# A change to a kernel

A Trainium2 kernel in raw Bass for eight cores. Each change is traced through the code before it is run; then its result is given, and at the end why.

## The inputs

From the reference program:

~~~python
D_MODEL = 1024
BATCH = 8
SEQ = 2048
DEPTH = 1
DEC_BATCH = 128
DEC_SEQ = 1
PAST_LEN = 16384
MIX = D_MODEL
POOL_WIDTH = MIX // 2
POOL_WINDOWS = (2, 4, 8, 16)
POOL_GROUPS = len(POOL_WINDOWS)
POOL_GROUP_W = POOL_WIDTH // POOL_GROUPS
POOL_HIST = max(POOL_WINDOWS) - 1
CONV_CH = MIX - POOL_WIDTH
CONV_K = 31
CONV_HIST = CONV_K - 1
IN_COLS = POOL_WIDTH + 2 * CONV_CH
N_MEM = 256
MEM_HEADS = 4
MEM_HEAD_DIM = D_MODEL // MEM_HEADS
D_FF = -(-8 * D_MODEL // (3 * 256)) * 256
EPS = 1e-6
def setup_inputs(seed: int = 0) -> dict:
    key = jax.random.key(seed)
    ks = jax.random.split(key, 32)
    f32 = jnp.float32
    def nrm(k, shape, scale=1.0):
        return jax.random.normal(k, shape, f32) * scale
    def gain(k, shape):
        return 1.0 + 0.05 * jax.random.normal(k, shape, f32)
    return {
        "x_prompt": nrm(ks[0], (BATCH, SEQ, D_MODEL)),
        "x_sample": nrm(ks[1], (DEC_BATCH, DEC_SEQ, D_MODEL)),
        "mem_prompt": nrm(ks[2], (BATCH, N_MEM, D_MODEL)),
        "state_pool": nrm(ks[3], (DEPTH, DEC_BATCH, POOL_HIST, POOL_WIDTH)),
        "state_conv": nrm(ks[4], (DEPTH, DEC_BATCH, CONV_HIST, CONV_CH), 0.5),
        "cache_mem_k": nrm(ks[5], (DEPTH, DEC_BATCH, N_MEM, MEM_HEADS, MEM_HEAD_DIM)),
        "cache_mem_v": nrm(ks[6], (DEPTH, DEC_BATCH, N_MEM, MEM_HEADS, MEM_HEAD_DIM)),
        "g_mix": gain(ks[7], (DEPTH, D_MODEL)),
        "w_in": nrm(ks[8], (DEPTH, D_MODEL, IN_COLS), D_MODEL ** -0.5),
        "pool_map_w": nrm(ks[9], (DEPTH, POOL_GROUPS, POOL_GROUP_W, POOL_GROUP_W), POOL_GROUP_W ** -0.5),
        "pool_map_b": nrm(ks[10], (DEPTH, POOL_WIDTH), 0.02),
        "pool_scale": gain(ks[11], (DEPTH, POOL_WIDTH)),
        "conv_dw_w": nrm(ks[12], (DEPTH, CONV_K, CONV_CH), CONV_K ** -0.5),
        "conv_dw_b": nrm(ks[13], (DEPTH, CONV_CH), 0.02),
        "conv_ln_g": gain(ks[14], (DEPTH, CONV_CH)),
        "conv_ln_b": nrm(ks[15], (DEPTH, CONV_CH), 0.02),
        "w_out": nrm(ks[16], (DEPTH, MIX, D_MODEL), MIX ** -0.5),
        "g_attn": gain(ks[17], (DEPTH, D_MODEL)),
        "g_mem": gain(ks[18], (DEPTH, D_MODEL)),
        "w_q": nrm(ks[19], (DEPTH, D_MODEL, D_MODEL), D_MODEL ** -0.5),
        "w_k": nrm(ks[20], (DEPTH, D_MODEL, D_MODEL), D_MODEL ** -0.5),
        "w_v": nrm(ks[21], (DEPTH, D_MODEL, D_MODEL), D_MODEL ** -0.5),
        "w_o": nrm(ks[22], (DEPTH, D_MODEL, D_MODEL), D_MODEL ** -0.5),
        "g_ffn": gain(ks[23], (DEPTH, D_MODEL)),
        "w_gate": nrm(ks[24], (DEPTH, D_MODEL, D_FF), D_MODEL ** -0.5),
        "w_up": nrm(ks[25], (DEPTH, D_MODEL, D_FF), D_MODEL ** -0.5),
        "w_down": nrm(ks[26], (DEPTH, D_FF, D_MODEL), D_FF ** -0.5),
        "g_final": gain(ks[27], (D_MODEL,)),
    }
~~~

## The kernel

This version passes the check below. Parts that the changes do not touch are left out, as marked.

~~~python
from contextlib import ExitStack
import numpy as np
import concourse.bass as bass
import concourse.mybir as mybir
from concourse.bass_utils import run_bass_kernel_spmd
F32 = mybir.dt.float32
BF16 = mybir.dt.bfloat16
AF = mybir.ActivationFunctionType
ALU = mybir.AluOpType
AX = mybir.AxisListType
D = 1024
SEQ = 2048
NS = 16
NMEM = 256
# ... lines 15 to 20 left out
TILES = ((0, 264), (264, 264), (528, 512), (1040, 512), (1552, 512))
X_TILES = ((0, 528), (528, 512), (1040, 512), (1552, 512))
QT = ((0, 1), (2,), (3,), (4,))
# ... lines 24 to 30 left out
C_GMIX, C_GATT, C_GFFN, C_GMEM, C_GFIN = 0, 8, 16, 24, 32
C_PB, C_PS, C_CB, C_LG, C_LB = 40, 44, 48, 52, 56
# ... lines 33 to 51 left out
class Signals:
# ... lines 53 to 57 left out
    def up(self, name, *key, by=1):
        stage = STAGE.get(name, name)
        if stage not in self.sem:
            self.sem[stage] = self.es.enter_context(self.nc.semaphore(stage))
        self.count[stage] = self.count.get(stage, 0) + by
        self.value[(name,) + key] = self.sem[stage], self.count[stage]
        return self.sem[stage], by
    def dma(self, name, *key):
        return self.up(name, *key, by=16)
    def at(self, *key):
        return (None, 1) if self.counting else self.value[key]
# ... lines 69 to 84 left out
        return b, old
def hcol(t):
    return 16 if t == 4 else TILES[t][0]
def norm_cols(key):
    if key[0] == "mem":
        return 0, NMEM
# ... lines 91 to 97 stand in the diff
TILE_STEPS = [(bk, t) for bk in range(NBK) for t in FFN_TILES]
GATES = [(0, 0), (1, 0), (0, 1), (1, 1), (0, 2), (1, 2), (0, 3), (1, 3)] + [(t, j) for t in (2, 3, 4) for j in range(4)]
WIN_AT = (0, 0, 1, 1)
SCORES_AT = [[], [], [], [], [0], [1], [], [2], [3, 4], [5], [6], [7], [8, 9], [10], [11, 12], [13, 14]]
# ... lines 102 to 108 stand in the diff
    return {("n4", 3): 1, ("n4", 4): 3, ("n4", 0): 1, ("mem", 0): 2}.get(key, 0)
def finals_on_gpsimd(t):
    return t in (3, 4)
def acc_before(key):
    before = [k for k in NORMS[:NORMS.index(key)] if acc_of(k) == acc_of(key)]
# ... lines 114 to 117 left out
def build_program():
# ... lines 119 to 124 left out
    mem_d = din("mem", [128, 8, NMEM])
# ... lines 126 to 147 left out
    with ExitStack() as es:
# ... lines 149 to 156 left out
        XT = [buf(32 * c, 32 * n, F32, "p (k t) -> p k t", k=8) for c, n in X_TILES]
        H = buf(66048, 33024, BF16, "p (k t) -> p k t", k=8)
# ... lines 159 to 165 left out
        F = 103168
# ... lines 167 to 179 left out
        mnt = H[:, 4:8, 1552:2064].rearrange("p i (j m) -> p i j m", j=2)
# ... lines 181 to 183 left out
        mem = buf(F + 32768, 8192, F32, "p (k m) -> p k m", k=8)
# ... lines 185 to 224 left out
        def xs(k, c0, n):
            i = max(0, c0 - NS) // 512
            o = c0 - X_TILES[i][0]
            return XT[i][:, k, o:o + n]
        epsc = con[:, C_EPS:C_EPS + 1]
        def col(c, n=1):
            return con[:, c:c + n]
# ... lines 232 to 245 left out
        def tensor_program(e, S):
# ... lines 247 to 259 left out
            def norm_sum(key):
                n = norm_cols(key)[1]
                b = bank_for("lnv", *key)
                e.wait_ge(*S.at(adder(key), *key, 7))
                e.matmul(out=bank(b)[:, 0:n], lhsT=onesf, rhs=acc[acc_of(key)][:, 0:n], start=True, stop=True).then_inc(
                    *S.up("sum", *key))
# ... lines 266 to 274 left out
            def token_sums(at):
                key = ("n2", at)
# ... lines 277 to 282 left out
            def w_in_pair(t, j):
                n, h0 = TILES[t][1], hcol(t)
                rhs = [H[:, k, h0:h0 + n] for k in range(8)]
                if t == 0:
                    e.wait_ge(*S.at("w_in%d" % j))
                b = bank_for("glu", t, j)
                for k in range(8):
                    if j == 0 and t != 1:
                        e.wait_ge(*S.at("h", "n1", t, k))
                    i = e.matmul(out=bank(b)[:, 0:n], lhsT=w_in[:, 2 * j, k, :], rhs=rhs[k], start=(k == 0), stop=(k == 7))
                i.then_inc(*S.up("v_ps", t, j))
                b = bank_for("gr" if late(t) else "sig", t, j)
                group(bank(b)[:, 0:n], [(w_in[:, 2 * j + 1, k, :], rhs[k]) for k in range(8)]).then_inc(*S.up("g_ps", t, j))
            def w_in_a(t):
                n, h0 = TILES[t][1], hcol(t)
                for j in range(4):
                    if t == 0 and j % 2 == 0:
                        e.wait_ge(*S.at("w_in%d" % (4 + j // 2)))
                    b = bank_for("a_dv" if late(t) else "a_sb", t, j)
                    group(bank(b)[:, 0:n], [(w_in[:, 8 + j, k, :], H[:, k, h0:h0 + n]) for k in range(8)]).then_inc(
                        *S.up("a_ps", t, j))
            def pool_map(q):
                for t in QT[q]:
                    n, h0 = TILES[t][1], hcol(t)
                    for g in range(4):
# ... lines 308 to 312 left out
                        e.wait_ge(*S.at("pooled", q, g))
                        e.matmul(out=bank(b)[:, 0:n], lhsT=wmap[:, g, :], rhs=H[:, g, h0:h0 + n], start=True,
# ... lines 315 to 326 left out
            def ln_sums(t):
                n, h0 = TILES[t][1], hcol(t)
                b = bank_for("ln_mean", t)
                if t == 0:
                    e.wait_ge(*S.at("cys_cast"))
                e.wait_ge(*S.at("cyv", t, 3))
                group(bank(b)[:, 0:n], [(ones, H[:, 4 + c, h0:h0 + n]) for c in range(4)]).then_inc(*S.up("ln_ps", t, 0))
                b = bank_for("ln_var", t)
                e.wait_ge(*S.at("lsq", t, 3))
                group(bank(b)[:, 0:n], [(ones, sqc[:, c, 0:n]) for c in range(4)]).then_inc(*S.up("ln_ps", t, 1))
# ... lines 337 to 347 left out
            def memory_rows(js, w, name, ready):
                for j in js:
                    if j % 2 == 0 and name == "k":
                        e.wait_ge(*S.at("w_k%d" % (j // 2)))
                    if j == 0:
                        if name == "v":
                            e.wait_ge(*S.at(ready))
                        e.wait_ge(*S.at("h", "mem", 0, 7))
# ... lines 356 to 379 left out
            def scores(n):
# ... lines 381 to 385 left out
                for half in range(2):
                    b = bank_for("ex", n, 2 * half + 1)
                    group(bank(b), [(H[:, k, unit_cols(n)], M[:, k, half * 512:(half + 1) * 512]) for k in range(8)]).then_inc(
# ... lines 389 to 441 left out
            def sample_out():
                b = bank_for("xs")
                e.wait_ge(*S.at("oT"))
                for d in range(8):
                    i = group(small(b)[:, d, :], [(w_o[:, i8, d * 128:(d + 1) * 128],
                                                   oT[:, i8 % 2, 32 * (i8 // 2):32 * (i8 // 2) + 16]) for i8 in range(8)])
                i.then_inc(*S.up("xs_ps"))
# ... lines 449 to 456 stand in the diff
            w_in_a(0)
            w_in_a(1)
            w_in_pair(2, 0)
            w_in_pair(2, 1)
            norm_sum(("n1", 2))
# ... lines 462 to 477 stand in the diff
            w_out_part(0, range(8))
            w_out_part(1, range(8))
            ln_sums(2)
            norm_sum(("n1", 4))
            w_in_a(3)
            pool_map(1)
            w_in_pair(4, 0)
            w_in_pair(4, 1)
            conv(2)
            w_in_pair(4, 2)
            w_in_pair(4, 3)
            ln_sums(3)
# ... lines 490 to 497 left out
            ln_sums(4)
# ... lines 499 to 537 left out
            def gate_up(bk, t, j):
# ... lines 539 to 541 left out
                if j == 0 and bk == 0:
                    e.wait_ge(*S.at("h", "n3", t, 7))
                b = bank_for("silu", bk, t, j)
                group(bank(b)[:, 0:n], [(wg[bk % 2][j][:, k, :], H[:, k, c0:c0 + n]) for k in range(8)]).then_inc(
                    *S.up("gate_ps", bk, t, j))
                b = bank_for("inter", bk, t, j)
                group(bank(b)[:, 0:n], [(wu[bk % 2][j][:, k, :], H[:, k, c0:c0 + n]) for k in range(8)]).then_inc(
# ... lines 549 to 558 left out
            for bk, (j0, nj) in enumerate(BLOCKS):
                for t in FFN_TILES:
                    for j in range(nj):
# ... lines 562 to 575 left out
                        if bk == 0 and t == 4 and j == 0:
                            norm_sum(("n3", 1))
                        if bk == 0:
# ... lines 579 to 586 left out
                            if t == 1 and j == 2:
                                norm_sum(("n3", 0))
# ... lines 589 to 592 left out
        def scalar_program(e, S):
            def squares(key, k0, k1, ready):
                c0, n = norm_cols(key)
                for k in range(k0, k1):
                    if k == 0:
                        for r in ready:
                            e.wait_ge(*S.at(*r))
                    if k >= 2:
                        e.wait_ge(*S.at(adder(key), *key, max(k - 2, 1)))
                    elif key in NORM_BEFORE:
# ... lines 603 to 608 stand in the diff
                if key[0] == "n1" and late(key[1]):
                    r = late_scale[key[1]]
                    if key[1] == 2:
                        s = s.rearrange("p (i x) -> p i x", i=2)
                e.wait_ge(*S.at("sum", *key))
                e.activation(out=r, in_=s, func=AF.Ln, scale=1.0 / D, bias=epsc).then_inc(
                    *S.up("lnv", *key))
                e.wait_ge(*S.at("lnv", *key))
                e.activation(out=r, in_=r, func=AF.Exp, scale=-0.5).then_inc(*S.up("rstd", *key))
            def gains(t, ks):
                c0, n = TILES[t]
                for k in ks:
                    x = xs(k, c0, n)
                    e.wait_ge(*S.at("sq", "n4", t, k))
                    e.activation(out=x, in_=x, func=AF.Copy, scale=col(C_GFIN + k)).then_inc(*S.up("gained", t, k))
            def sigmoid(t, j):
                n = TILES[t][1]
                i = GATES.index((t, j))
                if late(t):
                    e.wait_ge(*S.at("gr", t, j))
                    e.activation(out=sg[:, i % 2, 0:n], in_=sg[:, i % 2, 0:n], func=AF.Sigmoid).then_inc(*S.up("sig", t, j))
                else:
                    e.wait_ge(*S.at("g_ps", t, j))
                    e.wait_ge(*S.at("glu", *GATES[i - 2]))
                    e.activation(out=sg[:, i % 2, 0:n], in_=bank(B_("sig", t, j))[:, 0:n], func=AF.Sigmoid).then_inc(
                        *S.up("sig", t, j))
            def a_copies(t):
                c0, n, o = PROMPT[t]
                for j in range(4):
                    e.wait_ge(*S.at("a_ps", t, j))
                    src = bank(B_("a_sb", t, j))
                    if j == 0:
                        e.wait_ge(*S.at("a_halo", Q_OF[t]))
                    e.activation(out=a[:, j, 15 + o:15 + o + n], in_=src[:, c0:c0 + n], func=AF.Copy).then_inc(
                        *S.up("a_sb", t, j))
            def conv_copy(q, cs=range(4)):
                for c in cs:
                    e.wait_ge(*S.at("conv_ps", q, c))
                    src = bank(B_("cyv", QT[q][-1], c))
# ... lines 648 to 650 left out
                    for t in QT[q]:
# ... lines 652 to 655 left out
                        e.activation(out=cy[:, c, y0:y0 + n], in_=src[:, o:o + n], func=AF.Identity, bias=col(C_CB + c)).then_inc(
                            *S.up("cyv", t, c))
            def conv_sample():
                e.wait_ge(*S.at("cyp"))
                e.activation(out=cy[:, :, 0:NS], in_=cyp, func=AF.Copy).then_inc(*S.up("cy_sample"))
                e.activation(out=H[:, 4:8, 0:NS], in_=cyp, func=AF.Copy).then_inc(*S.up("cys_cast"))
# ... lines 662 to 670 left out
            def ln_rstd(t):
# ... lines 672 to 674 left out
                e.activation(out=r, in_=r, func=AF.Ln, bias=epsc, scale=1.0).then_inc(*S.up("ln_ln", t))
                e.wait_ge(*S.at("ln_ln", t))
                e.activation(out=r, in_=r, func=AF.Exp, scale=-0.5).then_inc(*S.up("ln_rstd", t))
            def ln_silu(t):
                n, y0, h0 = TILES[t][1], 264 * (t == 1), hcol(t)
                for c in range(4):
                    e.wait_ge(*S.at("ln_y", t, c))
                    e.activation(out=H[:, 4 + c, h0:h0 + n], in_=cy[:, c, y0:y0 + n], func=AF.Silu, scale=col(C_LG + c),
                                 bias=col(C_LB + c)).then_inc(*S.up("mixb", t, c))
            def mapped(t):
                n, h0 = TILES[t][1], hcol(t)
                for g in range(4):
# ... lines 687 to 689 left out
                    e.activation(out=H[:, g, h0:h0 + n], in_=bank(B_("pm", t, g))[:, 0:n], func=AF.Identity,
                                 scale=col(C_PS + g), bias=pbs[:, g:g + 1]).then_inc(*S.up("pm", t, g))
            def memory_copy(js, name, stage):
                for j in js:
                    e.wait_ge(*S.at(name + "_ps", j))
                    e.activation(out=stage[j], in_=bank(B_(name + "_st", j))[:, 0:256], func=AF.Copy).then_inc(
                        *S.up(name + "_st", j))
            def token_rstd(at):
                r = rs16[:, 4 * at:4 * at + 4]
                e.wait_ge(*S.at("tsum", at))
                e.activation(out=r, in_=bank(B_("tln", at))[:, 0:4], func=AF.Ln, scale=1.0 / D, bias=epsc).then_inc(
                    *S.up("tln", at))
                e.wait_ge(*S.at("tln", at))
                e.activation(out=r, in_=r, func=AF.Exp, scale=-0.5, bias=col(C_L16)).then_inc(*S.up("trs", at))
            def exps(n):
# ... lines 705 to 709 left out
                for h in range(4):
                    e.activation(out=pr[p_slot(n)][:, h * 256:(h + 1) * 256],
                                 in_=bank(B_("ex", n, h // 2 * 2 + 1))[:, (h % 2) * 256:(h % 2) * 256 + 256], func=AF.Exp,
                                 scale=rs16[:, n:n + 1], bias=stat[:, n % 3, 1, h:h + 1],
                                 accum_out=stat[:, n % 3, 2, h:h + 1]).then_inc(*S.up("ex", n, h))
            def turned(n):
# ... lines 716 to 719 left out
                e.activation(out=pT[:, :, 128 * u:128 * u + 128], in_=bank16(B_("pT", n)), func=AF.Copy).then_inc(*S.up("pT", n))
# ... lines 721 to 723 left out
            squares(("n1", 0), 0, 4, [("x0a",)])
            e.wait_ge(*S.at("x0b"))
            squares(("n1", 0), 4, 8, [])
            squares(("n1", 1), 0, 4, [])
            norm_rstd(("n1", 0))
            squares(("n1", 1), 4, 8, [])
            norm_rstd(("n1", 1))
            sigmoid(0, 0)
            sigmoid(1, 0)
            sigmoid(0, 1)
# ... lines 734 to 767 stand in the diff
            conv_copy(1, (2, 3))
            ln_squares(2)
            squares(("n1", 4), 0, 8, [("x3a",), ("x3b",)])
            ln_rstd(2)
            norm_rstd(("n1", 4))
# ... lines 773 to 775 left out
            sigmoid(4, 0)
            sigmoid(4, 1)
            conv_copy(2)
            ln_squares(3)
            sigmoid(4, 2)
            sigmoid(4, 3)
            e.wait_ge(*S.at("xo", 0, 7))
            e.activation(out=ss[:, 0:8, :], in_=xs(slice(0, 8), 0, NS), func=AF.Square).then_inc(*S.up("s_sq"))
# ... lines 784 to 787 left out
            squares(("n2", 0), 0, 8, [("xo", 2, 7)])
            e.wait_ge(*S.at("s_sum"))
            e.activation(out=ss[:, 9, :], in_=bank(B_("s_rstd"))[:, 0:NS], func=AF.Ln, scale=1.0 / D, bias=epsc).then_inc(
                *S.up("s_ln"))
            e.wait_ge(*S.at("s_ln"))
            e.activation(out=ss[:, 9, :], in_=ss[:, 9, :], func=AF.Exp, scale=-0.5).then_inc(*S.up("s_rstd"))
# ... lines 794 to 803 left out
            e.wait_ge(*S.at("pooled", 3, 3))
            for d in range(8):
                e.wait_ge(*S.at("M_ps", d, 0))
                e.activation(out=M[:, d, 0:512], in_=bank(B_("Ma", d)), func=AF.Copy).then_inc(*S.up("Ma", d))
            e.wait_ge(*S.at("cp"))
            e.wait_ge(*S.at("h2s"))
            for n in range(NU):
# ... lines 811 to 823 left out
                if n == 4:
                    for i8 in range(8):
                        e.wait_ge(*S.at("N_ps", i8, 0))
                        e.activation(out=N[:, i8, 0:512], in_=bank(B_("Na", i8)), func=AF.Copy).then_inc(*S.up("Na", i8))
# ... lines 828 to 839 left out
            for bk, (j0, nj) in enumerate(BLOCKS):
                for i, t in enumerate(FFN_TILES):
                    n = TILES[t][1]
                    for j in range(nj):
# ... lines 844 to 849 left out
                        if bk == 0:
# ... lines 851 to 864 left out
                            if t == 4 and j == 3:
                                e.wait_ge(*S.at("kv_used", 2 * NS - 1))
                                e.activation(out=o_s, in_=bank(7)[:, 256:512], func=AF.Copy).then_inc(*S.up("o_s"))
# ... lines 868 to 879 left out
            for k in range(8):
                e.wait_ge(*S.at("xf", NBK - 1, 0, k))
                if k in (2, 3):
                    e.wait_ge(*S.at("addv", "n4", 0, k - 1))
                if k == 0:
                    e.wait_ge(*S.at("addv", "n4", 1, 7))
                if k == 4:
                    e.wait_ge(*S.at("d_ps", NBK - 1, 1, 7))
                e.activation(out=sq[:, k % 2, 0:n] if k < 4 else sql[:, k - 4, 0:n], in_=xs(k, 0, n), func=AF.Square).then_inc(
                    *S.up("sq", "n4", 0, k))
            norm_rstd(("n4", 0))
        def chunk_adds(e, S, key, k1, k2):
            n, name, t = norm_cols(key)[1], adder(key), acc[acc_of(key)]
            for k in range(k1, k2):
                if k == 1:
                    before = acc_before(key)
                    if before:
                        if before[0] == "n2":
                            e.wait_ge(*S.at("tsum", before[1]))
                        elif before[0] == "n1" and late(before[1]):
                            e.wait_ge(*S.at("sum", *before))
                        elif before[0] == "n4":
                            e.wait_ge(*S.at("yg" if finals_on_gpsimd(before[1]) else "h", *before, 7))
                        else:
                            e.wait_ge(*S.at("h", *before, 7))
                else:
                    e.wait_ge(*S.at(name, *key, k - 1))
                e.wait_ge(*S.at("sq", *key, k))
                e.tensor_tensor(out=t[:, 0:n], in0=sq[:, 0, 0:n] if k == 1 else t[:, 0:n], in1=sq[:, k % 2, 0:n],
                                op=ALU.add).then_inc(*S.up(name, *key, k))
        def final_norm(e, S, t, ks):
            c0, n = TILES[t]
            r = acc[acc_of(("n4", t))][:, 0:n]
            e.wait_ge(*S.at("rstd", "n4", t))
            for k in ks:
                x = xs(k, c0, n)
                if finals_on_gpsimd(t):
                    e.wait_ge(*S.at("gained", t, k))
                    e.tensor_tensor(out=x, in0=x, in1=r, op=ALU.mult).then_inc(*S.up("yg", "n4", t, k))
                else:
                    e.scalar_tensor_tensor(out=x, in0=x, scalar=col(C_GFIN + k), in1=r, op0=ALU.mult, op1=ALU.mult).then_inc(
                        *S.up("h", "n4", t, k))
        def vector_program(e, S):
            def norm_rows(key, gain, dst, src=None, ks=range(8)):
                c0, n = norm_cols(key)
                e.wait_ge(*S.at("rstd", *key))
                for k in ks:
# ... lines 927 to 939 stand in the diff
                    out, src = [v.rearrange("p (i x) -> p i x", i=2) for v in (out, src)]
                return e.tensor_tensor(out=out, in0=src, in1=r, op=ALU.mult)
            def gate(t, j):
                n, i = TILES[t][1], GATES.index((t, j))
                e.wait_ge(*S.at("g_ps", t, j))
                if j == 0:
                    e.wait_ge(*S.at("rstd", "n1", t))
                if i >= 2:
                    e.wait_ge(*S.at("glu", *GATES[i - 2]))
                by_scale(t, sg[:, i % 2, 0:n], bank(B_("gr", t, j))[:, 0:n]).then_inc(*S.up("gr", t, j))
            def a_late(t):
                c0, n, o = PROMPT[t]
                r = late_scale[t]
                for j in range(4):
                    e.wait_ge(*S.at("a_ps", t, j))
                    src = bank(B_("a_dv", t, j))
                    if t == 2 and j == 0:
                        e.wait_ge(*S.at("a_halo", 1))
                    if t == 0:
                        e.tensor_tensor(out=sp[:, j, 15, :], in0=src[:, 0:NS], in1=r[:, 0:NS], op=ALU.mult).then_inc(
                            *S.up("as", j))
                    out = a[:, j, 15 + o:15 + o + n]
                    if t == 2:
                        by_scale(t, out, src).then_inc(*S.up("a_dv", t, j))
                    else:
                        e.tensor_tensor(out=out, in0=src[:, c0:c0 + n], in1=r[:, c0:c0 + n], op=ALU.mult).then_inc(
                            *S.up("a_dv", t, j))
# ... lines 967 to 980 left out
            def glu(t, j):
                c0, n, o = PROMPT[t]
                e.wait_ge(*S.at("v_ps", t, j))
                e.wait_ge(*S.at("sig", t, j))
                v = bank(B_("glu", t, j))
                s = sg[:, GATES.index((t, j)) % 2, :]
                if late(t):
                    by_scale(t, s[:, 0:TILES[t][1]], s[:, 0:TILES[t][1]]).then_inc(*S.up("sr", t, j))
                    e.wait_ge(*S.at("sr", t, j))
                if t == 0:
                    if j == 0:
                        e.wait_ge(*S.at("g0"))
                    e.tensor_tensor(out=sc[:, j, 30, :], in0=v[:, 0:NS], in1=s[:, 0:NS], op=ALU.mult).then_inc(
                        *S.up("glu_s", j))
                if t >= 2:
                    e.wait_ge(*S.at("rc%d" % (j // 2), Q_OF[t] - 1, 3))
                    e.tensor_copy(out=G[:, j, 0:30], in_=G[:, j, 512:542]).then_inc(*S.up("g_halo", t, j))
                if t == 4:
                    e.tensor_tensor(out=gl[:, j, :], in0=v[:, 480:512], in1=s[:, 480:512], op=ALU.mult).then_inc(
                        *S.up("gl", j))
                if t >= 2:
                    e.wait_ge(*S.at("g_halo", t, j))
                e.tensor_tensor(out=G[:, j, 30 + o:30 + o + n], in0=v[:, c0:c0 + n], in1=s[:, c0:c0 + n], op=ALU.mult
                                ).then_inc(*S.up("glu", t, j))
            def pooled(q, gs=range(4)):
                h0 = 16 if q == 0 else hcol(QT[q][0])
                for g in gs:
                    if g == 0:
                        e.wait_ge(*S.at("a_ps", QT[q][-1], 3))
                    e.wait_ge(*(S.at("head", g) if q == 0 else S.at("win", q, g)))
                    e.scalar_tensor_tensor(out=H[:, g, h0:h0 + 512], in0=pt[:, WIN_AT[g], 15:527], scalar=1.0 / POOL_W[g],
                                           in1=a[:, g, 15:527], op0=ALU.mult, op1=ALU.subtract).then_inc(
                        *S.up("pooled", q, g))
            def ln_stats(t):
# ... lines 1015 to 1026 left out
                e.scalar_tensor_tensor(out=var, in0=bank(B_("ln_var", t))[:, 0:n], scalar=1.0 / 512, in1=var,
                                       op0=ALU.mult, op1=ALU.subtract).then_inc(*S.up("ln_var", t))
# ... lines 1029 to 1034 left out
            def ln_scale(t):
                n, y0 = TILES[t][1], 264 * (t == 1)
                e.wait_ge(*S.at("ln_rstd", t))
                for c in range(4):
                    e.wait_ge(*S.at("ln_sub", t, c))
                    y = cy[:, c, y0:y0 + n]
                    e.tensor_tensor(out=y, in0=y, in1=cm[:, 1, y0:y0 + n], op=ALU.mult).then_inc(*S.up("ln_y", t, c))
# ... lines 1042 to 1062 left out
            def h2(at, ready, ks=range(8)):
# ... lines 1064 to 1066 left out
                for k in ks:
                    e.tensor_scalar(out=H[:, k, c0:c0 + 512], in0=xs(k, c0, 512), scalar1=col(C_GATT + k), scalar2=None,
                                    op0=ALU.mult).then_inc(*S.up("h2", at, k))
# ... lines 1070 to 1073 left out
            def maxima(n):
# ... lines 1075 to 1082 left out
                e.tensor_scalar(out=stat[:, i, 1, :], in0=stat[:, i, 0, :], scalar1=rs16[:, n:n + 1], scalar2=-1.0,
                                op0=ALU.mult, op1=ALU.mult).then_inc(*S.up("nb", n))
            def probabilities(n):
# ... lines 1086 to 1089 left out
                for h in range(4):
                    p = pr[p_slot(n)][:, h * 256:(h + 1) * 256]
                    e.tensor_scalar(out=p, in0=p, scalar1=stat[:, i, 3, h:h + 1], scalar2=None, op0=ALU.mult).then_inc(
                        *S.up("prob", n, h))
            def sample_softmax():
# ... lines 1095 to 1097 left out
                e.tensor_scalar(out=st_s[:, 1:2], in0=st_s[:, 0:1], scalar1=-0.0625, scalar2=None, op0=ALU.mult).then_inc(
                    *S.up("nb_s"))
                e.wait_ge(*S.at("ex_s"))
                e.reciprocal(out=st_s[:, 3:4], in_=st_s[:, 2:3]).then_inc(*S.up("rc_s"))
                e.wait_ge(*S.at("rc_s"))
                e.tensor_scalar(out=p_s, in0=p_s, scalar1=st_s[:, 3:4], scalar2=None, op0=ALU.mult).then_inc(*S.up("p_s"))
            e.wait_ge(*S.at("con"))
            e.tensor_tensor(out=diag.rearrange("p g k j -> p (g k) j"),
# ... lines 1106 to 1114 stand in the diff
            gate(1, 0)
            glu(0, 0)
            gate(0, 1)
            glu(1, 0)
            gate(1, 1)
            glu(0, 1)
            gate(0, 2)
            glu(1, 1)
            gate(1, 2)
            glu(0, 2)
            gate(0, 3)
            glu(1, 2)
            gate(1, 3)
# ... lines 1128 to 1170 stand in the diff
            ln_scale(2)
            h1(4)
            glu(4, 0)
            pooled(2, (0,))
            glu(4, 1)
            pooled(2, (1,))
            glu(4, 2)
            pooled(2, (2,))
            glu(4, 3)
            pooled(2, (3,))
# ... lines 1181 to 1188 left out
            pooled(3, (0,))
            chunk_adds(e, S, ("n2", 0), 1, 8)
            pooled(3, (1,))
            out_adds(3, range(4))
            pooled(3, (2,))
            out_adds(3, range(4, 8))
            pooled(3, (3,))
# ... lines 1196 to 1205 left out
            e.tensor_tensor(out=ss[:, 0:8, :], in0=xs(slice(0, 8), 0, NS), in1=ss[:, 9, :].unsqueeze(1).to_broadcast([128, 8, NS]),
                            op=ALU.mult).then_inc(*S.up("s_scaled"))
            e.wait_ge(*S.at("s_scaled"))
            e.tensor_tensor(out=H[:, :, 0:NS], in0=ss[:, 0:8, :], in1=col(C_GATT, 8).unsqueeze(2).to_broadcast([128, 8, NS]),
                            op=ALU.mult).then_inc(*S.up("h2s"))
# ... lines 1211 to 1239 left out
            for i_step, (bk, t, j) in enumerate(FFN_STEPS):
# ... lines 1241 to 1248 left out
                e.tensor_tensor(out=inter[i_tile % 2][:, j, 0:n], in0=bank(B_("inter", bk, t, j))[:, 0:n],
                                in1=fsg[:, i_step % 2, 0:n], op=ALU.mult).then_inc(*S.up("inter", bk, t, j))
# ... lines 1251 to 1282 left out
                        e.tensor_tensor(out=xs(slice(0, 8), 0, NS), in0=xs(slice(0, 8), 0, NS), in1=small(B_("xs")), op=ALU.add).then_inc(
                            *S.up("xs"))
# ... lines 1285 to 1297 left out
        def gpsimd_program(e, S):
# ... lines 1299 to 1307 left out
            def windows(q, gs=range(4)):
                for g in gs:
                    w = POOL_W[g]
                    for t in QT[q]:
                        if not late(t):
                            e.wait_ge(*S.at("a_sb", t, g))
                        else:
                            e.wait_ge(*S.at("a_dv", t, 3 if t == 1 else g))
                    if g == 0 and q == 0:
                        e.wait_ge(*S.at("a0"))
                    if g == 0 and q > 0:
                        e.wait_ge(*S.at("a_halo", q))
                    src, sh, i = a[:, g, :], 1, (0, 1, 1, 0)[g]
                    while sh < w:
                        if sh > 1:
                            e.wait_ge(*S.at("win_part", q, g, sh // 2))
                        elif g:
                            e.wait_ge(*S.at("win", q, g - 1))
                        if sh == 2:
                            e.wait_ge(*S.at("pooled", q, g - 1))
                        dst, lo = pt[:, i, :], 2 * sh - 1
                        last = 2 * sh == w
                        e.tensor_tensor(out=dst[:, lo:527], in0=src[:, lo:527], in1=src[:, lo - sh:527 - sh], op=ALU.add
                                        ).then_inc(*(S.up("win", q, g) if last else S.up("win_part", q, g, sh)))
                        src, i, sh = dst, 1 - i, 2 * sh
                    if q == 0:
                        e.wait_ge(*S.at("win", q, g))
                        o = pt[:, WIN_AT[g], 15:31]
                        e.tensor_tensor(out=o, in0=o, in1=col(C_IC + 16 * g, 16), op=ALU.mult).then_inc(*S.up("head", g))
            def a_halo(q):
                e.wait_ge(*S.at("pooled", q - 1, 3))
                e.tensor_copy(out=a[:, :, 0:15], in_=a[:, :, 512:527]).then_inc(*S.up("a_halo", q))
# ... lines 1340 to 1352 left out
            def sample_conv(cs=range(4)):
                e.wait_ge(*S.at("sc"))
                for c in cs:
                    e.wait_ge(*S.at("glu_s", c))
                    if c:
                        e.wait_ge(*S.at("cy_s", c - 1))
                    e.tensor_tensor(out=ect, in0=sc[:, c], in1=col(C_CW + c * CONV_K, CONV_K).unsqueeze(2).to_broadcast(
                        [128, CONV_K, NS]), op=ALU.mult).then_inc(*S.up("ect", c))
                    e.wait_ge(*S.at("ect", c))
                    m = CONV_K
                    while m > 1:
                        k = (m + 1) // 2
                        if m < CONV_K:
                            e.wait_ge(*S.at("ect_sum", c, m))
                        e.tensor_tensor(out=ect[:, 0:m - k, :], in0=ect[:, 0:m - k, :], in1=ect[:, k:m, :], op=ALU.add).then_inc(
                            *S.up("ect_sum", c, k))
                        m = k
                    e.wait_ge(*S.at("ect_sum", c, 1))
                    e.tensor_scalar(out=cys[:, c, :], in0=ect[:, 0, :], scalar1=col(C_CS + c), scalar2=None, op0=ALU.add
                                    ).then_inc(*S.up("cy_s", c))
            def adds(key, k1, k2):
                chunk_adds(e, S, key, k1, k2)
            def load_kv(i):
                if i >= 3:
                    e.wait_ge(*S.at("kv_used", i - 3))
                src = ck_d[i] if i < NS else cv_d[i - NS]
                e.dma_start(out=ring[:, i % 3, :], in_=src.rearrange("p c n -> p (c n)")).then_inc(*S.dma("kv%d" % (i % 3), i))
            def load_j(bk, j):
                if bk >= 2:
                    e.wait_ge(*S.at("d_ps", bk - 2, 0, 7))
                e.dma_start(out=wj[bk % 2][j], in_=w_f_d[BLOCKS[bk][0] + j]).then_inc(*S.dma("wj%d%d" % (bk % 2, j), bk))
            def load_w_in(i):
                e.dma_start(out=w_in[:, 2 * i:2 * i + 2], in_=w_in_d[:, 2 * i:2 * i + 2]).then_inc(*S.dma("w_in%d" % i))
# ... lines 1386 to 1393 left out
            e.wait_ge(*S.at("w_in0"))
            load_w_in(2)
            e.wait_ge(*S.at("w_in1"))
            load_w_in(3)
            e.wait_ge(*S.at("w_in2"))
# ... lines 1399 to 1407 stand in the diff
            e.dma_start(out=w_out[:, 0:4], in_=w_out_d[:, 0:4]).then_inc(*S.dma("w_out0"))
            sample_windows()
            pooled_sample()
            e.wait_ge(*S.at("h", "mem", 0, 7))
# ... lines 1412 to 1417 stand in the diff
                e.wait_ge(*S.at("g_ps", 4, i))
                e.dma_start(out=w_k[:, 2 * i:2 * i + 2], in_=w_k_d[:, 2 * i:2 * i + 2]).then_inc(*S.dma("w_k%d" % i))
            a_halo(3)
            windows(3, (0, 1))
            e.wait_ge(*S.at("conv_ps", 3, 3))
            e.dma_start(out=w_qt, in_=w_qt_d).then_inc(*S.dma("w_qt"))
            windows(3, (2, 3))
            e.wait_ge(*S.at("k_ps", 7))
            e.dma_start(out=w_q, in_=w_q_d).then_inc(*S.dma("w_q"))
# ... lines 1427 to 1431 left out
            e.wait_ge(*S.at("pooled", 3, 3))
            e.dma_start(out=w_v, in_=w_v_d).then_inc(*S.dma("w_v"))
            e.wait_ge(*S.at("q_ps"))
            e.dma_start(out=w_o, in_=w_o_d).then_inc(*S.dma("w_o"))
# ... lines 1436 to 1438 left out
            for n in range(NU):
                for k in SCORES_AT[n - 1] if n else []:
                    load_kv(k + 3)
                if n < 3:
                    adds(("n2", 1), max(3 * n, 1), min(3 * n + 3, 8))
# ... lines 1444 to 1483 left out
        def sync_program(e, S):
            def x_rows(dram, i, k0, k1):
                c0, n = X_TILES[i]
                return dram[:, 8 * c0 + k0 * n:8 * c0 + k1 * n].rearrange("p (k t) -> p k t", k=k1 - k0)
            def load_x(i, *halves):
                for z in halves:
                    e.dma_start(out=XT[i][:, 4 * z:4 * z + 4, :], in_=x_rows(x_d, i, 4 * z, 4 * z + 4)).then_inc(
                        *S.dma("x%d%s" % (i, "ab"[z])))
            def store_y(t, z):
                c0, n = TILES[t]
                i = max(0, t - 1)
                o = c0 - X_TILES[i][0]
                e.dma_start(out=x_rows(y_d, i, 4 * z, 4 * z + 4)[:, :, o:o + n], in_=XT[i][:, 4 * z:4 * z + 4, o:o + n]).then_inc(
                    *S.dma("y_store"))
            def shifted(q):
                for c in (0, 2):
                    for t in QT[q]:
                        e.wait_ge(*S.at("glu", t, c + 1))
                    if q:
                        e.wait_ge(*S.at("conv_ps", q - 1, c + 1))
                    for s in range(4):
                        e.dma_start(out=R[32 * s:32 * s + 32, c // 2], in_=G[:, c:c + 2, s:s + 540]).then_inc(
                            *S.dma("rc%d" % (c // 2), q, s))
            e.dma_start(out=con, in_=con_d).then_inc(*S.dma("con"))
            load_x(0, 0, 1)
            e.wait_ge(*S.at("w_in3"))
            load_x(1, 0)
            e.wait_ge(*S.at("w_in4"))
# ... lines 1512 to 1521 stand in the diff
                e.dma_start(out=cyp[32 * i:32 * i + 32], in_=cys[i:128:4]).then_inc(*S.dma("cyp"))
            e.dma_start(out=cs_d, in_=sc[:, :, 1:31, :]).then_inc(*S.dma("cs"))
            e.wait_ge(*S.at("sp"))
            e.wait_ge(*S.at("as", 3))
            e.dma_start(out=ps_d, in_=sp[:, :, 1:16, :]).then_inc(*S.dma("ps"))
# ... lines 1527 to 1535 left out
            e.dma_start(out=pp_d, in_=a[:, :, 512:527]).then_inc(*S.dma("pp"))
            e.wait_ge(*S.at("gl", 3))
            e.dma_start(out=cp_d, in_=gl[:, :, 2:32]).then_inc(*S.dma("cp"))
            for j in range(8):
                e.wait_ge(*S.at("k_st", j))
                e.dma_start(out=ko_d[:, j, :], in_=kst[j]).then_inc(*S.dma("kv_store%d" % (j % 4), "k", j))
            for j in range(8):
                e.wait_ge(*S.at("v_st", j))
                e.dma_start(out=vo_d[:, j, :], in_=vst[j]).then_inc(*S.dma("kv_store%d" % (j % 4), "v", j))
# ... lines 1545 to 1656 left out
~~~

## The check

Each version is built for the chip and then run in the instruction-level simulator with its race detector on. The run must end, and the outputs must be finite and agree with the reference within bounds. A version can fail by a data race, a semaphore race, a deadlock, NaN or inf, wrong values, a read of memory that it has not written, or a refusal by the build. The simulator fills memory that was never written with NaN and refuses most reads of bytes that still belong to an earlier tile. The race detector takes semaphore waits and drains, with what follows from them, as order. Queue order serves between TensorE's matmuls and transposes, except in the row-tile case below; on another engine it does not order a compute instruction's write after an earlier compute instruction's read, whatever the distance. It also counts as data races, when nothing orders them, two engines on one PSUM bank and 32-partition quadrant, reads included; two matmuls from different row tiles of one tiling mode into one bank and quadrant; and two Pool instructions in which different Q7 cores both read or both write the same 16 partitions, the cores being counted from each operand's start partition. A wait on an engine's compute instruction covers its earlier compute instructions. Most reads of SBUF or PSUM bytes last written under another tensor's name are refused, padding included.

## Change 1, to the kernel above

~~~diff
--- before.py
+++ after.py
@@ -91,7 +91,7 @@
     if key[0] == "n2":
         return ATT[key[1]], 512
     return TILES[key[1]]
-NORMS = ([("n1", 0), ("n1", 1), ("n1", 2), ("n1", 3), ("mem", 0), ("n1", 4)] + [("n2", a) for a in range(4)]
+NORMS = ([("n1", 0), ("n1", 1), ("n1", 2), ("mem", 0), ("n1", 3), ("n1", 4)] + [("n2", a) for a in range(4)]
          + [("n3", t) for t in FFN_TILES] + [("n4", t) for t in FFN_TILES])
 NORM_BEFORE = {k: NORMS[i - 1] for i, k in enumerate(NORMS) if i}
 FFN_STEPS = [(bk, t, j) for bk in range(NBK) for t in FFN_TILES for j in range(BLOCKS[bk][1])]
@@ -102,7 +102,7 @@
 VALUES_AT = {(2, 2): [0], (2, 3): [1], (2, 4): [2], (2, 5): [3], (3, 0): [4], (3, 1): [5], (3, 2): [6], (3, 3): [7], (3, 4): [8],
              (3, 5): [9], (4, 0): [10, 11], (4, 1): [12], (4, 2): [13, 14], (4, 3): [15]}
 def adder(key):
-    return "addg" if key == ("n3", 2) or key[0] == "n2" and key[1] else "addv"
+    return "addg" if key in (("mem", 0), ("n1", 4), ("n3", 2)) or key[0] == "n2" and key[1] else "addv"
 def late(t):
     return t <= 2
 def acc_of(key):
@@ -449,8 +449,8 @@
             e.wait_ge(*S.at("onesf"))
             norm_sum(("n1", 0))
             w_in_pair(0, 0)
+            w_in_pair(1, 0)
             norm_sum(("n1", 1))
-            w_in_pair(1, 0)
             for j in (1, 2, 3):
                 w_in_pair(0, j)
                 w_in_pair(1, j)
@@ -462,16 +462,16 @@
             w_in_pair(2, 2)
             w_in_pair(2, 3)
             conv(0, (0, 1))
+            norm_sum(("mem", 0))
             norm_sum(("n1", 3))
             conv(0, (2, 3))
-            for j in range(4):
-                w_in_pair(3, j)
-                if j == 0:
-                    norm_sum(("mem", 0))
-                if j == 1:
-                    ln_sums(0)
-                    ln_sums(1)
             w_in_a(2)
+            w_in_pair(3, 0)
+            w_in_pair(3, 1)
+            ln_sums(0)
+            ln_sums(1)
+            w_in_pair(3, 2)
+            w_in_pair(3, 3)
             conv(1, (0, 1))
             pool_map(0)
             conv(1, (2, 3))
@@ -603,6 +603,13 @@
                         e.wait_ge(*S.at(adder(NORM_BEFORE[key]), *NORM_BEFORE[key], 7))
                     e.activation(out=sq[:, k % 2, 0:n], in_=mem[:, k, :] if key[0] == "mem" else xs(k, c0, n),
                                  func=AF.Square).then_inc(*S.up("sq", *key, k))
+            def h_scaled(ks):
+                c0, n = TILES[2]
+                for k in ks:
+                    if k % 4 == 0:
+                        e.wait_ge(*S.at("x1%s" % "ab"[k // 4]))
+                    e.activation(out=H[:, k, c0:c0 + n], in_=xs(k, c0, n), func=AF.Copy, scale=col(C_GMIX + k)).then_inc(
+                        *S.up("h", "n1", 2, k))
             def norm_rstd(key):
                 n = norm_cols(key)[1]
                 r, s = acc[acc_of(key)][:, 0:n], bank(B_("lnv", *key))[:, 0:n]
@@ -734,34 +741,34 @@
             sigmoid(1, 1)
             sigmoid(0, 2)
             sigmoid(1, 2)
+            h_scaled(range(4))
             sigmoid(0, 3)
             sigmoid(1, 3)
-            squares(("n1", 2), 0, 4, [("x1a",)])
-            e.wait_ge(*S.at("x1b"))
-            squares(("n1", 2), 4, 8, [])
+            h_scaled(range(4, 8))
+            squares(("n1", 2), 0, 8, [])
             norm_rstd(("n1", 2))
             sigmoid(2, 0)
             sigmoid(2, 1)
+            squares(("mem", 0), 0, 8, [("mem",)])
             squares(("n1", 3), 0, 4, [("x2a",)])
             sigmoid(2, 2)
             e.wait_ge(*S.at("x2b"))
             squares(("n1", 3), 4, 8, [])
             sigmoid(2, 3)
+            norm_rstd(("mem", 0))
             norm_rstd(("n1", 3))
-            squares(("mem", 0), 0, 8, [("mem",)])
             conv_copy(0)
-            norm_rstd(("mem", 0))
             sigmoid(3, 0)
             conv_sample()
+            sigmoid(3, 1)
             ln_squares(0)
             ln_squares(1)
             ln_rstd(0)
             ln_rstd(1)
-            sigmoid(3, 1)
+            sigmoid(3, 2)
+            sigmoid(3, 3)
             ln_silu(0)
-            sigmoid(3, 2)
             ln_silu(1)
-            sigmoid(3, 3)
             conv_copy(1, (0, 1))
             mapped(0)
             mapped(1)
@@ -927,13 +934,12 @@
                     e.scalar_tensor_tensor(out=dst(k), in0=src[:, k, c0:c0 + n] if src else xs(k, c0, n), scalar=col(gain + k),
                                            in1=acc[acc_of(key)][:, 0:n], op0=ALU.mult, op1=ALU.mult).then_inc(
                         *S.up("h", *key, k))
-            def h_late(t, ks=range(8)):
-                c0, n = X_TILES[t // 2]
+            def h_late(ks):
                 for k in ks:
                     if k % 4 == 0:
-                        e.wait_ge(*S.at("x%d%s" % (t // 2, "ab"[k // 4])))
-                    e.tensor_scalar(out=H[:, k, c0:c0 + n], in0=xs(k, c0, n), scalar1=col(C_GMIX + k), scalar2=None,
-                                    op0=ALU.mult).then_inc(*S.up("h", "n1", t, k))
+                        e.wait_ge(*S.at("x0%s" % "ab"[k // 4]))
+                    e.tensor_scalar(out=H[:, k, 0:528], in0=XT[0][:, k, :], scalar1=col(C_GMIX + k), scalar2=None,
+                                    op0=ALU.mult).then_inc(*S.up("h", "n1", 0, k))
             def by_scale(t, out, src):
                 r = late_scale[t]
                 if t == 2:
@@ -1106,9 +1112,9 @@
                             in0=col(C_WS, 128).unsqueeze(2).to_broadcast([128, 128, 32]),
                             in1=col(C_MASK, 32).unsqueeze(1).to_broadcast([128, 128, 32]), op=ALU.mult).then_inc(*S.up("diag"))
             e.tensor_tensor(out=pbs, in0=col(C_PB, 4), in1=col(C_PS, 4), op=ALU.mult).then_inc(*S.up("pbs"))
-            h_late(0, (0,))
+            h_late((0,))
             for k in range(1, 8):
-                h_late(0, (k,))
+                h_late((k,))
                 chunk_adds(e, S, ("n1", 0), k, k + 1)
             chunk_adds(e, S, ("n1", 1), 1, 8)
             gate(0, 0)
@@ -1128,43 +1134,36 @@
             glu(0, 3)
             glu(1, 3)
             a_late(0)
-            h_late(2, range(4))
+            chunk_adds(e, S, ("n1", 2), 1, 4)
             a_late(1)
-            h_late(2, range(4, 8))
-            chunk_adds(e, S, ("n1", 2), 1, 8)
-            pooled(0, (0,))
+            chunk_adds(e, S, ("n1", 2), 4, 8)
             gate(2, 0)
             gate(2, 1)
-            pooled(0, (1,))
             glu(2, 0)
-            chunk_adds(e, S, ("n1", 3), 1, 4)
             gate(2, 2)
             glu(2, 1)
-            pooled(0, (2,))
+            chunk_adds(e, S, ("n1", 3), 1, 4)
+            gate(2, 3)
+            glu(2, 2)
             chunk_adds(e, S, ("n1", 3), 4, 8)
-            gate(2, 3)
-            pooled(0, (3,))
-            glu(2, 2)
             glu(2, 3)
             h1(3)
-            chunk_adds(e, S, ("mem", 0), 1, 8)
-            norm_rows(("mem", 0), C_GMEM, lambda k: mnt[:, k // 2, k % 2, :], src=mem)
+            pooled(0)
+            a_late(2)
             glu(3, 0)
+            glu(3, 1)
             ln_stats(0)
             ln_centre(0)
             ln_stats(1)
             ln_centre(1)
-            glu(3, 1)
+            norm_rows(("mem", 0), C_GMEM, lambda k: mnt[:, k // 2, k % 2, :], src=mem)
+            glu(3, 2)
             ln_scale(0)
-            glu(3, 2)
+            glu(3, 3)
             ln_scale(1)
-            glu(3, 3)
-            a_late(2)
             pooled(1)
             out_adds(0, range(4))
-            chunk_adds(e, S, ("n1", 4), 1, 4)
             out_adds(0, range(4, 8))
-            chunk_adds(e, S, ("n1", 4), 4, 8)
             out_adds(1, range(8))
             ln_stats(2)
             ln_centre(2)
@@ -1399,9 +1398,10 @@
             load_w_in(4)
             e.wait_ge(*S.at("w_in3"))
             load_w_in(5)
-            for i in range(4):
-                windows(0, (i,))
-                sample_conv((i,))
+            sample_conv((0, 1))
+            adds(("mem", 0), 1, 8)
+            sample_conv((2, 3))
+            windows(0)
             e.wait_ge(*S.at("w_in5"))
             e.dma_start(out=wmap, in_=wmap_d).then_inc(*S.dma("wmap"))
             e.dma_start(out=idb, in_=id_d).then_inc(*S.dma("idb"))
@@ -1412,6 +1412,7 @@
             e.dma_start(out=w_out[:, 4:8], in_=w_out_d[:, 4:8]).then_inc(*S.dma("w_out1"))
             a_halo(1)
             windows(1)
+            adds(("n1", 4), 1, 8)
             a_halo(2)
             windows(2)
             for i in range(4):
@@ -1512,10 +1513,9 @@
             load_x(1, 1)
             e.wait_ge(*S.at("w_in5"))
             e.dma_start(out=sc[:, :, 0:30, :], in_=sc_d).then_inc(*S.dma("sc"))
+            e.dma_start(out=mem, in_=mem_d).then_inc(*S.dma("mem"))
             load_x(2, 0, 1)
             shifted(0)
-            e.wait_ge(*S.at("w_in5"))
-            e.dma_start(out=mem, in_=mem_d).then_inc(*S.dma("mem"))
             e.dma_start(out=sp[:, :, 0:15, :], in_=sp_d).then_inc(*S.dma("sp"))
             e.wait_ge(*S.at("cy_s", 3))
             for i in range(4):
~~~

### Trace

1. The hunks in order.
 - `NORMS`: ("mem", 0) moves ahead of ("n1", 3), which changes `NORM_BEFORE`.
 - `adder`: ("mem", 0) and ("n1", 4) move to "addg".
 - TensorE start: `w_in_pair(1, 0)` goes before `norm_sum(("n1", 1))`.
 - TensorE middle: mem's sum goes earlier, `w_in_a(2)` goes before `w_in_pair(3, ..)`, and `ln_sums` sits between pairs.
 - ScalarE: new `h_scaled` writes `H[:, k, 528:1040]` and signals "h", "n1", 2, k.
 - ScalarE order: `h_scaled` calls, mem squares before ("n1", 3), sigmoids moved.
 - VectorE: `h_late` keeps only tile 0/1, columns 0 to 527.
 - VectorE order: tile-2 `h_late` goes, as do mem and ("n1", 4) adds; `pooled(0)` and `a_late(2)` move.
 - Pool: `sample_conv`, mem adds, `windows(0)`, and later ("n1", 4) adds.
 - SP: mem is loaded before x2.

2. Norm order and `sq`. Does any square overwrite a slot that an adder still reads? The first square of mem waits for `adder(("n1", 2))`, that is addv ("n1", 2) k=7. The first square of ("n1", 3) waits for addg mem k=7. The first square of ("n1", 4) waits for addv ("n1", 3) k=7, and of ("n2", 0) for addg ("n1", 4) k=7. Inside a norm, k=2 waits for add 1, k=5 for add 3, k=7 for add 5. The adder's name comes from the same function on both sides, so the slots are covered.

3. Accumulators. `acc_of` gives 2 for mem and 0 for the n1 and n2 keys. For ("n1", 4) the latest acc-0 predecessor is ("n1", 3), not late, so the Pool add waits on "h", "n1", 3, 7, after the VectorE multiplies that read acc 0. For ("n1", 3) it is ("n1", 2), which is late, and the wait is on "sum". Lines 114 to 117, which pick the one predecessor, are left out. With that one reservation the accumulators are ordered.

4. Operands of the new code. ScalarE's Copy takes fp32 from SBUF and writes bf16 to SBUF with a [128, 1] scale; the Trainium skill's ScalarE page states that scale may be such an operand. The Pool adds use acc and `sq` in SBUF, not PSUM. `xs(k, 528, 512)` gives i = 512 // 512 = 1 and o = 528 - 528 = 0, the whole of `XT[1]`. `h_scaled` waits x1a at k=0 and x1b at k=4. `squares(("n1", 2), 0, 8, [])` follows those waits on the same queue. The data side closes.

5. Signals of `h_scaled`. It ends in `*S.up("h", "n1", 2, k)`. Which semaphore is that? In `up`, `stage = STAGE.get(name, name)` looks at the name alone, so key and engine play no part. Then `self.count[stage] = self.count.get(stage, 0) + by`, and the value recorded for the key is that running count. VectorE's `h_late`, `norm_rows` and `final_norm` signal "h" too. Whatever STAGE holds, both engines count on one semaphore, in the order in which the engine programs are traced. Elsewhere the kernel keeps names apart by engine: addv/addg, a_sb/a_dv, "yg" against "h" in `final_norm`.

6. Suspicion: do the recorded counts match the order of execution? Suppose the programs are traced as they are defined, ScalarE before VectorE. `h_scaled` takes counts 1 to 8. VectorE's `h_late((0,))` then takes 9, and its k=7 takes 16. TensorE's `w_in_pair(0, 0)` has j == 0 and t != 1, so at k=0 it waits "h" >= 9.

7. Execution under those numbers. VectorE's eight `h_late` instructions bring the semaphore from 0 to 8. After the adds it reaches `gate(0, 0)`, which waits `S.at("g_ps", 0, 0)`. That is signalled in `w_in_pair(0, 0)`, which stands at "h" >= 9. ScalarE goes through its squares and rstds to `sigmoid(0, 0)`; `late(0)` is true, so it waits `S.at("gr", 0, 0)`, VectorE's gate. `h_scaled(range(4))` comes six sigmoids later on that queue. The ninth increment therefore never comes: TensorE waits for ScalarE's `h_scaled`, ScalarE for VectorE, VectorE for TensorE.

8. The other trace order. If VectorE is traced first, `h_late` gets 1 to 8, and every later VectorE "h" follows, up to `final_norm` of the last tiles. ScalarE's `h_scaled` gets values above all of those. `w_in_pair(2, 0)` waits for its k=0 value, which needs nearly all of VectorE's increments, some of n4's included. VectorE cannot reach n4 without `w_in_pair(2, 0)`: `gate(2, 0)` waits "g_ps", 2, 0. At that point the semaphore stands at about 16, from tile 0's eight and ScalarE's eight. This order hangs as well. Lines 53 to 57 and the code that calls the programs are left out, but the printed `up` allows no count by engine.

9. Could the semaphore race be reported first? In the order of step 7, ScalarE's "h" increments never execute, so no wait is met by a mix of increments; the run simply stops. In the order of step 8 both engines do raise "h" before the stop, so an unordered increment could be flagged. The definition order favours the stop.

10. Remaining places. `sample_conv` needs sc and `glu_s`, both earlier than mem's squares in their own queues. The Pool's `windows(0)` for g=1 waits "pooled", 0, 0, which VectorE issues at `pooled(0)` after `h1(3)`; that chain needs ("n1", 3) rstd, whose squares wait for mem adds, and those precede `windows(0)` on Pool. No second cycle shows there. `w_in_a(2)` before `w_in_pair(3, ..)` pairs with `a_late(2)` before `glu(3, 0)`; the bank waits are unseen.

11. Weighing. The data moves are well guarded. The shared "h" count is met first: at TensorE's first projection in the definition order, and in the other order at tile 2. Both end in a standstill on every schedule, so the forecast is a hang, with a semaphore race as the weaker alternative.

Verdict before the run: it deadlocks (chance of passing: 6 in 100).

### Result

The version deadlocked.

~~~text
DeadlockException: Deadlock detected!
simulate(): machine quiescent with 5 timeline(s) still parked — deadlock:
  Core 0: PE waits for ACT, ACT waits for PE.
  Core 0: PE is stuck at I-50 (EventSemaphore, just before kernel.py:292): h (Sem124) is 8 and must be >= 9. ACT I-6332 (Activation, kernel.py:611) would add 1, but comes 17 instructions after I-6315, where ACT is stuck; 95 more instructions would add to it.
  Core 0: ACT is stuck at I-6315 (EventSemaphore, just before kernel.py:621): sum (Sem100) is 1 and must be >= 2. PE I-91 (Matmult, kernel.py:264) would add 1, but comes 41 instructions after I-50, where PE is stuck; 14 more instructions would add to it.
  Core 0: DVE is stuck at I-7625 (EventSemaphore, just before kernel.py:947): g_ps (Sem102) is 0 and must be >= 1. PE I-73 (Matmult, kernel.py:258) would add 1, but comes 23 instructions after I-50, where PE is stuck; 19 more instructions would add to it.
  Core 0: PL is stuck at I-9536 (EventSemaphore, just before kernel.py:1358): glu_s (Sem149) is 0 and must be >= 1. DVE I-7636 (TensorTensor, kernel.py:999) would add 1, but comes 11 instructions after I-7625, where DVE is stuck; 3 more instructions would add to it.
  Core 0: SP is stuck at I-10067 (EventSemaphore, just before kernel.py:1506): glu (Sem150) is 0 and must be >= 3. DVE I-7637 (TensorTensor, kernel.py:1009) would add 1, but comes 12 instructions after I-7625, where DVE is stuck; 19 more instructions would add to it.
~~~

## Trying a fix

Steps 5 to 7 found this fault: ScalarE's `h_scaled` took counts 1 to 8 of h (Sem124), `h_late((0,))` took 9, and PE at I-50 sees 8. ACT I-6332 would add the ninth. A repair needs a ScalarE-only count; "gained" adds no semaphore. Step 10 missed a second cycle: `a_late(2)` waits "a_halo", 1, while Pool before `a_halo(1)` waits "h", "mem", 0, 7, now signalled after `a_late(2)`.

~~~diff
--- before.py
+++ after.py
@@ -289,5 +289,5 @@
                 for k in range(8):
                     if j == 0 and t != 1:
-                        e.wait_ge(*S.at("h", "n1", t, k))
+                        e.wait_ge(*S.at("gained" if t == 2 else "h", "n1", t, k))
                     i = e.matmul(out=bank(b)[:, 0:n], lhsT=w_in[:, 2 * j, k, :], rhs=rhs[k], start=(k == 0), stop=(k == 7))
                 i.then_inc(*S.up("v_ps", t, j))
@@ -610,5 +610,5 @@
                         e.wait_ge(*S.at("x1%s" % "ab"[k // 4]))
                     e.activation(out=H[:, k, c0:c0 + n], in_=xs(k, c0, n), func=AF.Copy, scale=col(C_GMIX + k)).then_inc(
-                        *S.up("h", "n1", 2, k))
+                        *S.up("gained", "n1", 2, k))
             def norm_rstd(key):
                 n = norm_cols(key)[1]
@@ -1409,7 +1409,7 @@
             sample_windows()
             pooled_sample()
+            a_halo(1)
             e.wait_ge(*S.at("h", "mem", 0, 7))
             e.dma_start(out=w_out[:, 4:8], in_=w_out_d[:, 4:8]).then_inc(*S.dma("w_out1"))
-            a_halo(1)
             windows(1)
             adds(("n1", 4), 1, 8)
~~~

"h" is left to VectorE and "gained" to ScalarE, whose queue order matches the recorded counts, so each wait stands for the instruction it names. `a_halo(1)` needs only "pooled", 0, 3, so VectorE can pass `a_late(2)` and reach mem's rows. The risks are a left-out wait on "h", "n1", 2, which would lack its key, and the unseen bank assignments and overlaps under the new order. A pass is more likely than not. Chance of passing: 70 in 100.

The patched version passed the check.

The pass, in the simulator and not on a chip, shows the cause right and the three hunks together enough. The patch cures the count: "gained" is signalled by ScalarE alone in the printed lines. That no left-out line raises it or waits on "h", "n1", 2 was assumed. No part of the change is given up. The patch was not run without the `a_halo(1)` hunk, so the need for that hunk rests on the code and is unproven by a run.

## Why change 1 failed

The deciding rule is the code's `up`: `self.count[stage] = self.count.get(stage, 0) + by` counts per semaphore in trace order and takes no notice of the engine. In the passing kernel VectorE's queue alone raised the projections' "h" counts, tile 2's `h_late` included, so trace order and execution order agreed.

For the second cycle the rule is that a queue held at a wait issues nothing behind it. Before the change `norm_rows` for mem stood ahead of `a_late(2)` on VectorE, so Pool's wait for mem's "h" was always met before `a_halo(1)` was needed.

A chip would hang too: the Trainium skill's page on hangs lists unsatisfiable semaphore waits as a cause.

The trace in hindsight. The forecast was right. Steps 5 and 6 and the opening of step 7 decided it.

Step 7 is false in "ScalarE goes through its squares and rstds to `sigmoid(0, 0)`": ScalarE stops at `norm_rstd(("n1", 1))`, with sum at 1 and 2 needed. So its "ScalarE for VectorE" is false as well; ScalarE waits for TensorE.

Step 10's "No second cycle shows there" rests only on `sample_conv` and the `windows(0)` chain. It also named `a_late(2)`, yet missed its `a_halo` wait, which closes a cycle with Pool's wait on mem's "h". The patched version does not have that cycle.

Steps 6 and 8 left the trace order open; the message settles ScalarE before VectorE. Step 9's doubt is settled: the stop came first.

To carry over. When a producer moves to another engine, check whether its signal name shares a running count with the old engine, and recompute the values that waiters record. When a wait moves ahead on one queue, follow it to what the signalling queue itself waits for.
